# A change to a kernel

A Trainium2 kernel in Tile for eight cores. Each change is traced through the code before it is run; then its result is given, and at the end why.

## The inputs

From the reference program:

~~~python
D_MODEL = 1024
BATCH = 1
SEQ = 512
DEPTH = 1
ML_HEADS = 4
ML_HEAD_DIM = 128
ML_WIDTH = ML_HEADS * ML_HEAD_DIM
ML_CHUNK = 64
CONV_WIDTH = 4
AT_HEADS = 8
AT_HEAD_DIM = 64
AT_WIDTH = AT_HEADS * AT_HEAD_DIM
MIX_WIDTH = ML_WIDTH + AT_WIDTH
MOBA_BLOCK = 256
MOBA_TOPK = 3
MOBA_QCHUNK = 64
EPS = 1e-6
PROJ_SIZES = (2 * ML_WIDTH, ML_WIDTH, ML_WIDTH, ML_WIDTH, ML_HEADS, ML_HEADS, AT_WIDTH, AT_WIDTH, AT_WIDTH, AT_WIDTH)
PROJ_WIDTH = 4 * ML_WIDTH + ML_WIDTH + 2 * ML_HEADS + 4 * AT_WIDTH
kernel_name = 'hybrid_mlstm_moba_alibi'
_drawn_inputs = setup_float32
def setup_float32(seed: int = 0) -> dict:
    key = jax.random.key(0)
    ks = jax.random.split(key, 12)
    f32 = jnp.float32
    x = jax.random.normal(ks[0], (BATCH, SEQ, D_MODEL), f32)
    norm_w = 1.0 + 0.05 * jax.random.normal(ks[1], (DEPTH, D_MODEL), f32)
    w_in = jax.random.normal(ks[2], (DEPTH, D_MODEL, PROJ_WIDTH), f32) * D_MODEL ** -0.5
    b_igate = 0.1 * jax.random.normal(ks[3], (DEPTH, ML_HEADS), f32)
    b_fgate = jnp.linspace(3.0, 6.0, ML_HEADS, dtype=f32)[None, :] + 0.1 * jax.random.normal(ks[4], (DEPTH, ML_HEADS), f32)
    conv_w = jax.random.normal(ks[5], (DEPTH, CONV_WIDTH, 2 * ML_WIDTH), f32) * CONV_WIDTH ** -0.5
    conv_b = 0.02 * jax.random.normal(ks[6], (DEPTH, 2 * ML_WIDTH), f32)
    mlstm_norm_w = 1.0 + 0.05 * jax.random.normal(ks[7], (DEPTH, ML_WIDTH), f32)
    q_norm_w = 1.0 + 0.05 * jax.random.normal(ks[8], (DEPTH, AT_HEAD_DIM), f32)
    k_norm_w = 1.0 + 0.05 * jax.random.normal(ks[9], (DEPTH, AT_HEAD_DIM), f32)
    w_out = jax.random.normal(ks[10], (DEPTH, MIX_WIDTH, D_MODEL), f32) * MIX_WIDTH ** -0.5
    return {'x': x, 'norm_w': norm_w, 'w_in': w_in, 'b_igate': b_igate, 'b_fgate': b_fgate,
            'conv_w': conv_w, 'conv_b': conv_b, 'mlstm_norm_w': mlstm_norm_w,
            'q_norm_w': q_norm_w, 'k_norm_w': k_norm_w, 'w_out': w_out}
def setup_float32(seed=0):
    import zlib
    import numpy as np
    out = dict(_drawn_inputs(seed))
    spreads = {}
    factors = {'b_igate': 200.0, 'conv_b': 7.187, 'mlstm_norm_w': 3.007, 'q_norm_w': 8.0, 'k_norm_w': 8.0}
    for name, (base, spread) in spreads.items():
        noise = np.random.default_rng([zlib.crc32(name.encode()), seed]).standard_normal(out[name].shape)
        drawn = base * np.exp(spread * noise) if base else spread * noise
        out[name] = __import__('jax').numpy.asarray(drawn.astype(out[name].dtype))
    for name, factor in factors.items():
        out[name] = (out[name] * factor).astype(out[name].dtype)
    return out
def setup_inputs():
    return {k: jnp.asarray(v).astype(jnp.bfloat16) for k, v in setup_float32(0).items()}
~~~

## The kernel

This version passes the check below.

~~~python
import concourse.bass as bass
from concourse import mybir
from concourse.replica_groups import get_cc_xor_peer_info
BF = mybir.dt.bfloat16
F32 = mybir.dt.float32
OP = mybir.AluOpType
AF = mybir.ActivationFunctionType
ET = mybir.EngineType
NEG = -1e30
EPS = 1e-6
LNEXP = "natural_log_exp_and_others"
EXPTANH = "exp_and_others"
def input_shard_spec():
    return {}
def _bc(col, n):
    return col.unsqueeze(2).broadcast_to([128, col.shape[1], n])
class _Arm:
    def __init__(self, tc, sb, ps, C, ins, pid):
        self.tc, self.nc, self.sb, self.psp, self.C, self.ins, self.pid = tc, tc.nc, sb, ps, C, ins, pid
    def ps(self, shape, dt, name):
        return self.psp.tile(shape, dt, name=name, tag="b", bufs=6)
    def t(self, shape, dt, name):
        return self.sb.tile(shape, dt, name=name)
    def warm(self, n, w=512):
        for _ in range(n):
            self.nc.tensor.matmul(self.C["pw"][:, 0:w], self.C["ones"][:], self.C["wz"][:, 0:w], start=True, stop=True)
    def level(self, n):
        for _ in range(n):
            self.nc.vector.memset(self.C["junk"][:], 0.0)
    def cols(self, rows, n, name):
        nc = self.nc
        pv = self.ps([128, n], BF, "p" + name)
        nc.tensor.transpose(pv[:], rows[0:n, :], self.C["ident"][0:n, 0:n])
        c = self.t([128, n], F32, name)
        nc.vector.tensor_copy(c[:], pv[:])
        return c
    def front(self):
        nc, C, xt = self.nc, self.C, self.C["xt"]
        xT = self.xT = self.t([128, 8, 512], BF, "xT")
        ss = self.ss = self.t([128, 4], F32, "ss")
        ja = self.t([128, 1024], BF, "ja")
        jd = self.t([128, 1024], BF, "jd")
        self.warm(3)
        nw = self.cols(C["rows"], 8, "nwc")
        def square(i, eng):
            if eng == 0:
                nc.scalar.activation(ja[:], xt[:, i, :], AF.Square, accum_out=ss[:, i:i + 1])
            else:
                nc.vector.tensor_tensor_reduce(jd[:], xt[:, i, :], xt[:, i, :], 1.0, 0.0, OP.mult, OP.add, ss[:, i:i + 1])
        square(0, 0)
        square(1, 1)
        for hf in range(2):
            pts = [self.ps([128, 4, 256], BF, f"pt{hf}{b}") for b in range(2)]
            blocks = [(pts[k % 2][:, k // 2, :], k % 2) for k in range(8)]
            for u in range(2):
                for k in (range(8) if u == 0 else (0, 2, 4, 6, 1, 3, 5, 7)):
                    nc.tensor.transpose(blocks[k][0][:, u * 128:(u + 1) * 128], xt[:, 2 * hf + u, k * 128:(k + 1) * 128], C["ident"][:])
            for k in range(8):
                dst, (src, eng) = xT[:, k, hf * 256:(hf + 1) * 256], blocks[k]
                if eng == 0:
                    nc.scalar.mul(dst, src, nw[:, k:k + 1])
                else:
                    nc.vector.tensor_scalar_mul(dst, src, nw[:, k:k + 1])
        self.warm(2)
        square(2, 0)
        square(3, 1)
        L = self.t([128, 4], F32, "L")
        rs = self.rs = self.t([128, 4], F32, "rs")
        nc.scalar.activation(L[:], ss[:], AF.Ln, bias=C["eps"][:], scale=1.0 / 1024)
        nc.scalar.activation(rs[:], L[:], AF.Exp, scale=-0.5)
    def halve(self):
        hrs = self.t([128, 4], F32, "hrs")
        self.nc.gpsimd.tensor_scalar_mul(hrs[:], self.rs[:], 0.5)
        return hrs
    def arm(self, sb, pid):
        self.sb, self.pid = sb, pid
        return self
    def proj_cm(self, w, name, p=None, step=512):
        p = self.ps([128, 512], F32, name) if p is None else p
        for a in range(0, 512, step):
            for k in range(8):
                self.nc.tensor.matmul(p[:, a:a + step], w[:, k, :], self.xT[:, k, a:a + step], start=(k == 0), stop=(k == 7))
        return p
    def proj_tm(self, w, i, n, name, p=None):
        p = self.ps([128, n], F32, name)[:] if p is None else p
        for k in range(8):
            self.nc.tensor.matmul(p, self.xT[:, k, i * 128:(i + 1) * 128], w[:, k, :], start=(k == 0), stop=(k == 7))
        return p
    def finish(self, y, i, scale, eng):
        nc = self.nc
        pt = self.ps([128, 128], BF, "pty")
        nc.tensor.transpose(pt[:], y, self.C["ident"][:])
        dst = self.C["send"][:, i // 2, i % 2, :, :]
        src = pt[:].unsqueeze(1).broadcast_to([128, 4, 128])
        if eng == 0:
            nc.scalar.mul(dst, src, scale)
        else:
            nc.vector.tensor_scalar_mul(dst, src, scale)
def _mlstm(A, load_wout):
    tc, nc, C, ins, pid = A.tc, A.nc, A.C, A.ins, A.pid
    w_in = ins["w_in"]
    def sect(off):
        return w_in[0, :, bass.ds(pid * 128 + off, 128)].rearrange("(k p) c -> p k c", p=128)
    wv = A.t([128, 8, 136], BF, "wv")
    wq = A.t([128, 8, 128], BF, "wq")
    wk = A.t([128, 8, 128], BF, "wk")
    woz = A.t([128, 8, 256], BF, "woz")
    cb = A.t([1, 2, 128], BF, "cb")
    gb = A.t([128, 8], BF, "gb")
    rows = A.t([8, 128], BF, "rowsm")
    nwm = A.t([128, 1], BF, "nwm")
    for u in range(0, 8, 4):
        nc.sync.dma_start(out=wq[:, u:u + 4, :], in_=sect(0)[:, u:u + 4, :])
    nc.sync.dma_start(out=rows[0:8, :], in_=ins["conv_w"][0].rearrange("t (a c) -> a t c", a=2)[:, :, bass.ds(pid * 128, 128)])
    nc.sync.dma_start(out=wk[:], in_=sect(512))
    nc.sync.dma_start(out=wv[:, :, 0:128], in_=sect(1024))
    nc.sync.dma_start(out=wv[:, :, 128:136], in_=w_in[0, :, 2560:2568].rearrange("(k p) c -> p k c", p=128))
    nc.sync.dma_start(out=gb[:, 0:4], in_=ins["b_igate"][0:1, :].broadcast_to([128, 4]))
    nc.sync.dma_start(out=gb[:, 4:8], in_=ins["b_fgate"][0:1, :].broadcast_to([128, 4]))
    nc.sync.dma_start(out=cb[:], in_=ins["conv_b"][0:1, :].rearrange("o (h c) -> o h c", h=2)[:, :, bass.ds(pid * 128, 128)])
    nc.sync.dma_start(out=nwm[:], in_=ins["mlstm_norm_w"][0, bass.ds(pid * 128, 128)].rearrange("(p o) -> p o", o=1))
    nc.sync.dma_start(out=woz[:, :, 0:128], in_=sect(1536))
    nc.sync.dma_start(out=woz[:, :, 128:256], in_=sect(2048))
    load_wout(0, pid)
    ident, ones, identF, onesF, trilF, zer = (C[n] for n in ("ident", "ones", "identF", "onesF", "trilF", "zer"))
    vb = A.t([128, 4, 129], BF, "vb")
    nc.gpsimd.memset(vb[:, :, 128:129], 1.0)
    xps = [A.t([128, 516], BF, f"xp{n}") for n in range(2)]
    for n in range(2):
        nc.gpsimd.memset(xps[n][:, 0:4], 0.0)
    rs = A.rs
    wq4 = A.t([128, 1], F32, "wq4")
    dg = A.t([128, 8, 128], BF, "dg")
    pq = A.proj_cm(wq, "pq", C["pf0"], 256)
    cols = A.cols(rows, 8, "mc")
    for n in range(8):
        nc.gpsimd.tensor_scalar_mul(dg[:, n, :], ident[:], cols[:, n:n + 1])
    hrs = A.halve()
    nc.gpsimd.tensor_scalar_mul(wq4[:], nwm[:], 0.25)
    dgR = A.t([128, 2, 4, 128], BF, "dgR")
    nc.vector.tensor_mul(dgR[:, 0], ident[:].unsqueeze(1).broadcast_to([128, 4, 128]), _bc(rs[:], 128))
    def rest(i):
        nc.vector.scalar_tensor_tensor(dgR[:, 1, i, :], ident[:], rs[:, i:i + 1], dgR[:, 0, i, :], OP.mult, OP.subtract)
    for i in range(4):
        rest(i)
    pk = A.proj_cm(wk, "pk")
    g = A.t([128, 2, 4], F32, "g")
    gbd = gb[:].rearrange("p (a b) -> p a b", a=2)[:, :, bass.ds(pid, 1)].rearrange("p a b -> p (a b)")
    nf = A.t([128, 4], F32, "nf")
    gi, gf = g[:, 0, :], g[:, 1, :]
    for i in range(4):
        pv = A.proj_tm(wv, i, 136, "pvt")
        gd = pv[:, 128:136].rearrange("p (a b) -> p a b", a=2)[:, :, bass.ds(pid, 1)].rearrange("p a b -> p (a b)")
        nc.vector.scalar_tensor_tensor(g[:, :, i], gd, rs[:, i:i + 1], gbd, OP.mult, OP.add)
        if i == 3:
            nc.vector.scalar_tensor_tensor(nf[:], gf, -1.0, gf, OP.mult, OP.max)
            nc.scalar.activation(nf[:], nf[:], AF.Exp, scale=-1.0)
            nc.scalar.activation(nf[:], nf[:], AF.Ln, bias=1.0)
        else:
            nc.scalar.mul(vb[:, i, 0:128], pv[:, 0:128], rs[:, i:i + 1])
        if i == 0:
            pR = A.ps([128, 512], F32, "pR")
            for u in range(2):
                nc.tensor.matmul(pR[:], ones[:], dgR[:, u].rearrange("p a b -> p (a b)"), start=(u == 0), stop=(u == 1))
            rsb = A.t([128, 512], F32, "rsb")
            nc.scalar.copy(rsb[:], pR[:])
        elif i < 3:
            nc.vector.tensor_mul(xps[i - 1][:, 4:516], (pq if i == 1 else pk)[:], rsb[:])
    lf = A.t([128, 4], F32, "lf")
    nc.vector.scalar_tensor_tensor(lf[:], gf, 0.0, nf[:], OP.min, OP.subtract)
    lc = A.t([128, 4], F32, "lc")
    nc.vector.tensor_tensor_scan(lc[:], lf[:], zer[:, 0:4], 0.0, OP.add, OP.add)
    nc.scalar.mul(vb[:, 3, 0:128], pv[:, 0:128], rs[:, 3:4])
    nc.scalar.preload_act_table_set(EXPTANH)
    bc = A.t([128, 4], F32, "bc")
    ac = A.t([128, 4], F32, "ac")
    dgA = A.t([128, 4, 128], BF, "dgA")
    def cumsum():
        pb = A.ps([128, 4], F32, "pb")
        nc.tensor.matmul(pb[:], trilF[:], lf[:], start=True, stop=False)
        nc.tensor.matmul(pb[:], onesF[:], lc[:], start=False, stop=True)
        nc.vector.tensor_copy(bc[:], pb[:])
        nc.vector.tensor_sub(ac[:], gi, bc[:])
        nc.vector.tensor_mul(dgA[:], ident[:].unsqueeze(1).broadcast_to([128, 4, 128]), _bc(ac[:], 128))
    W = [A.t([128, 512 - 128 * j], F32, f"W{j}") for j in range(4)]
    def weights(j):
        nc.scalar.activation(W[j][:], M[:, 128 * j:512], AF.Exp, bias=ac[:, j:j + 1], scale=-1.0)
        nc.gpsimd.affine_select(W[j][:, 0:128], W[j][:, 0:128], pattern=[[1, 128]], compare_op=OP.is_ge, fill=0.0, base=0, channel_multiplier=-1)
    def conv(n, between=None):
        pc = A.ps([128, 512], F32, f"pc{n}")
        nc.tensor.matmul(pc[:], cb[:, n, :], C["orow"][:], start=True, stop=False)
        for t in range(4):
            if t == 1 and between:
                between()
            nc.tensor.matmul(pc[:], dg[:, 4 * n + t, :], xps[n][:, 1 + t:513 + t], start=False, stop=(t == 3))
        e = A.t([128, 512], F32, f"e{n}")
        nc.scalar.activation(e[:], pc[:], AF.Tanh, scale=0.5)
        s = A.t([128, 512], BF, f"s{n}")
        def silu():
            nc.vector.scalar_tensor_tensor(s[:], e[:], 1.0, pc[:], OP.add, OP.mult)
            return s
        return silu
    E = A.t([128, 4], F32, "E")
    M = A.t([128, 512], BF, "M")
    qc = conv(0)
    kc1 = conv(1, cumsum)
    qT = qc()
    pA = A.ps([128, 512], F32, "pA")
    nc.tensor.matmul(pA[:], ones[:], dgA[:].rearrange("p a b -> p (a b)"), start=True, stop=True)
    nc.vector.tensor_tensor_scan(M[:], pA[:], zer[:], 0.0, OP.max, OP.max)
    kT = kc1()
    def floor():
        for j in range(4):
            nc.tensor.matmul(C["pw"][:, j:j + 1], M[0:1, 128 * j:128 * j + 128], ones[0:1, 0:1], start=True, stop=True)
        nc.vector.tensor_add(E[:], C["pw"][:, 0:4], bc[:])
    th = A.t([128, 4, 256], F32, "th")
    zs = A.t([128, 4, 128], F32, "zs")
    hs = A.t([128, 4, 128], F32, "hs")
    pz = []
    def gates(i):
        if i < 2:
            p = A.ps([128, 256], F32, "poz")[:]
        else:
            p = C["pf0"][:, (i - 2) * 256:(i - 1) * 256]
        A.proj_tm(woz, i, 256, "poz", p)
        nc.scalar.activation(th[:, i, :], p, AF.Tanh, scale=hrs[:, i:i + 1])
        pz.append(p)
    def silu(i):
        nc.vector.scalar_tensor_tensor(zs[:, i, :], th[:, i, 128:256], 1.0, pz[i][:, 128:256], OP.add, OP.mult)
    P, pS = [], []
    def score(j):
        n = 512 - 128 * j
        p = A.ps([128, 512], F32, f"pS{j}")
        nc.tensor.matmul(p[:, 0:n], kT[:, 128 * j:128 * j + 128], qT[:, 128 * j:512], start=True, stop=True)
        pS.append(p)
        P.append(A.t([128, n], BF, f"P{j}"))
    def decay(j, a, b):
        nc.vector.scalar_tensor_tensor(P[j][:, a:b], pS[j][:, a:b], 0.25 * 128 ** -0.5, W[j][:, a:b], OP.mult, OP.mult)
    pns = []
    def context(h):
        pn = A.ps([128, 2, 129], F32, f"pn{h}")
        for i in range(2 * h, 2 * h + 2):
            for j in range(i + 1):
                nc.tensor.matmul(pn[:, i % 2, :], P[j][:, 128 * (i - j):128 * (i - j) + 128], vb[:, j, :], start=(j == 0), stop=(j == i))
        pns.append(pn)
    d = A.t([128, 4], F32, "d")
    s2 = A.t([128, 4], F32, "s2")
    r = A.t([128, 4], F32, "r")
    sl = [slice(0, 2), slice(2, 4)]
    def head(h):
        nc.vector.scalar_tensor_tensor(hs[:, sl[h], :], th[:, sl[h], 0:128], 1.0, pns[h][:, :, 0:128], OP.add, OP.mult)
    def norm(h):
        den = pns[h][:, :, 128:129].rearrange("p a b -> p (a b)")
        nc.vector.scalar_tensor_tensor(d[:, sl[h]], den, -1.0, E[:, sl[h]], OP.mult, OP.max)
        sq = A.t([128, 2, 128], F32, f"sq{h}")
        nc.vector.tensor_tensor_reduce(sq[:, 0, :], hs[:, 2 * h, :], hs[:, 2 * h, :], 1.0 / 512, 0.0, OP.mult, OP.add, s2[:, 2 * h:2 * h + 1])
        nc.vector.tensor_max(d[:, sl[h]], d[:, sl[h]], den)
        nc.vector.tensor_tensor_reduce(sq[:, 1, :], hs[:, 2 * h + 1, :], hs[:, 2 * h + 1, :], 1.0 / 512, 0.0, OP.mult, OP.add, s2[:, 2 * h + 1:2 * h + 2])
        nc.vector.scalar_tensor_tensor(d[:, sl[h]], d[:, sl[h]], EPS, d[:, sl[h]], OP.mult, OP.mult)
        nc.vector.tensor_add(s2[:, sl[h]], s2[:, sl[h]], d[:, sl[h]])
        nc.gpsimd.tensor_tensor(out=r[:, sl[h]], in0=s2[:, sl[h]], in1=C["nhalf"][:], op=OP.pow)
        nc.gpsimd.tensor_mul(r[:, sl[h]], r[:, sl[h]], rs[:, sl[h]])
    def scaled(i):
        y = A.t([128, 128], BF, f"y{i}")
        nc.vector.scalar_tensor_tensor(y[:], hs[:, i, :], r[:, i:i + 1], zs[:, i, :], OP.mult, OP.mult)
        return y
    weights(0)
    weights(1)
    gates(0)
    gates(1)
    floor()
    weights(2)
    weights(3)
    nc.scalar.activation(E[:], E[:], AF.Exp, scale=-1.0)
    nc.gpsimd.tensor_scalar_min(E[:], E[:], 1e18)
    for j in range(4):
        score(j)
    gates(2)
    decay(0, 0, 256)
    decay(1, 0, 384)
    silu(0)
    silu(1)
    context(0)
    decay(0, 256, 512)
    decay(2, 0, 256)
    head(0)
    norm(0)
    decay(3, 0, 128)
    gates(3)
    context(1)
    ys = [scaled(0), scaled(1)]
    A.finish(ys[0][:], 0, wq4[:], 1)
    A.finish(ys[1][:], 1, wq4[:], 1)
    head(1)
    norm(1)
    silu(2)
    silu(3)
    ys += [scaled(2), scaled(3)]
    A.warm(2)
    A.finish(ys[2][:], 2, wq4[:], 0)
    A.finish(ys[3][:], 3, wq4[:], 1)
def _attn(A, load_wout):
    tc, nc, C, ins, pid = A.tc, A.nc, A.C, A.ins, A.pid
    w_in = ins["w_in"]
    def sect(off):
        return w_in[0, :, bass.ds(pid * 128 + (off - 512), 128)].rearrange("(k p) c -> p k c", p=128)
    wt = {n: A.t([128, 8, 128], BF, "aw" + n) for n in "qk"}
    wvz = A.t([128, 8, 256], BF, "awvz")
    rows = A.t([2, 128], BF, "rowsa")
    for u in range(0, 8, 4):
        nc.sync.dma_start(out=wt["q"][:, u:u + 4, :], in_=sect(2568)[:, u:u + 4, :])
    nc.sync.dma_start(out=wt["k"][:], in_=sect(3080))
    for u in range(2):
        nc.sync.dma_start(out=rows[0:1, u * 64:u * 64 + 64], in_=ins["q_norm_w"][0:1, :])
        nc.sync.dma_start(out=rows[1:2, u * 64:u * 64 + 64], in_=ins["k_norm_w"][0:1, :])
    nc.sync.dma_start(out=wvz[:, :, 0:128], in_=sect(3592))
    nc.sync.dma_start(out=wvz[:, :, 128:256], in_=sect(4104))
    load_wout(1, pid - 4)
    ident, ones = C["ident"], C["ones"]
    slope = A.t([128, 8], F32, "slope")
    for hd in range(8):
        nc.gpsimd.memset(slope[:, hd:hd + 1], 2.0 ** -(hd + 1))
    sl = slope[:, bass.ds(pid * 2 - 8, 2)]
    half = A.t([128, 2], F32, "half")
    nc.gpsimd.memset(half[:], 0.0)
    nc.gpsimd.memset(half[0:64, 0:1], 1.0)
    nc.gpsimd.memset(half[64:128, 1:2], 1.0)
    blk = A.t([128, 128], BF, "blk")
    nc.gpsimd.memset(blk[:], 0.0)
    nc.gpsimd.memset(blk[0:64, 0:64], 1.0 / 64)
    nc.gpsimd.memset(blk[64:128, 64:128], 1.0 / 64)
    va = A.t([128, 4, 2, 65], BF, "va")
    nc.gpsimd.memset(va[:, :, :, 64:65], 1.0)
    kr = A.t([128, 512], F32, "kr")
    nc.gpsimd.iota(kr[:], pattern=[[1, 512]], base=0, channel_multiplier=0, allow_small_or_imprecise_dtypes=True)
    kc = A.t([128, 4], F32, "kc")
    nc.gpsimd.iota(kc[:], pattern=[[128, 4]], base=0, channel_multiplier=1, allow_small_or_imprecise_dtypes=True)
    sls = A.t([128, 2], F32, "sls")
    nc.gpsimd.tensor_copy(sls[:], sl)
    al, bk = [], []
    for hd in range(2):
        a = A.t([128, 512], F32, f"al{hd}")
        nc.gpsimd.tensor_scalar_mul(a[:], kr[:], sls[:, hd:hd + 1])
        al.append(a)
        b = A.t([128, 4], F32, f"bk{hd}")
        nc.gpsimd.tensor_scalar_mul(b[:], kc[:], sls[:, hd:hd + 1])
        bk.append(b)
    rs = A.rs
    hrs = A.halve()
    em = A.t([128, 4], F32, "em")
    nc.vector.tensor_scalar(em[:], A.ss[:], EPS / 1024, EPS * EPS, OP.mult, OP.add)
    dE = A.t([128, 4, 128], BF, "dE")
    for i in range(4):
        nc.vector.tensor_scalar_mul(dE[:, i, :], ident[:], em[:, i:i + 1])
    nident = A.t([128, 128], BF, "nident")
    nc.gpsimd.tensor_scalar_mul(nident[:], ident[:], -1.0)
    qz = A.t([128, 2, 512], BF, "qz")
    kT = A.t([128, 512], BF, "kTa")
    zs = []
    def square(n, p):
        s = A.t([128, 512], BF, "sq" + n)
        nc.scalar.activation(s[:], p[:], AF.Square)
        return s
    def value(i):
        p = A.proj_tm(wvz, i, 256, "apv")
        src = p[:, 0:128].rearrange("p (a b) -> p a b", a=2)
        if i == 0:
            nc.vector.tensor_scalar_mul(va[:, i, :, 0:64], src, rs[:, i:i + 1])
        else:
            nc.scalar.mul(va[:, i, :, 0:64], src, rs[:, i:i + 1])
        t = A.t([128, 128], F32, f"ath{i}")
        z = A.t([128, 128], F32, f"azs{i}")
        def gate():
            nc.scalar.activation(t[:], p[:, 128:256], AF.Tanh, scale=hrs[:, i:i + 1])
            return close
        def close():
            nc.vector.scalar_tensor_tensor(z[:], t[:], 1.0, p[:, 128:256], OP.add, OP.mult)
            nc.gpsimd.tensor_scalar_mul(z[:], z[:], hrs[:, i:i + 1])
        zs.append(z)
        return gate
    pq = A.proj_cm(wt["q"], "apq", C["pf0"], 256)
    sq = square("q", pq)
    cols = A.cols(rows, 2, "ac2")
    A.level(17)
    wc = A.t([128, 1], F32, "wc")
    nc.gpsimd.tensor_scalar(wc[:], cols[:, 0:1], cols[:, 1:2], 0.125, OP.mult, OP.mult)
    nc.gpsimd.tensor_scalar_mul(half[:], half[:], wc[:])
    pk = A.proj_cm(wt["k"], "apk")
    sk = square("k", pk)
    mx = A.t([128, 2, 4], F32, "mx")
    dm = A.t([128, 2, 4, 128], BF, "dm")
    junk2 = A.t([128, 512], BF, "junk2")
    Ps = {}
    def rowmax(hd, i):
        n = 128 * (i + 1)
        pS = A.ps([128, 512], F32, "pSa")
        nc.tensor.matmul(pS[:, 0:n], qz[:, hd, 128 * i:n], kT[:, 0:n], start=True, stop=False)
        nc.tensor.matmul(pS[:, n - 128:n], ident[:], C["maskQ"][:], start=False, stop=True)
        nc.vector.tensor_tensor_reduce(junk2[:, 0:n], pS[:, 0:n], al[hd][:, 0:n], 1.0, -3e38, OP.add, OP.max, mx[:, hd, i:i + 1])
    def diag(hd):
        for i in range(4):
            nc.scalar.mul(dm[:, hd, i, :], nident[:], mx[:, hd, i:i + 1])
    def scaled(hd):
        nc.vector.scalar_tensor_tensor(qz[:, hd, :], pq[:], half[:, hd:hd + 1], rq[:], OP.mult, OP.mult)
    def sums(n, s):
        pss = A.ps([128, 512], F32, "pss" + n)
        nc.tensor.matmul(pss[:], ones[:], dE[:].rearrange("p a b -> p (a b)"), start=True, stop=False)
        nc.tensor.matmul(pss[:], blk[:], s[:], start=False, stop=True)
        r = A.t([128, 512], F32, "r" + n)
        nc.scalar.activation(r[:], pss[:], AF.Ln)
        nc.scalar.activation(r[:], r[:], AF.Exp, scale=-0.5)
        return r
    rq = sums("q", sq)
    rk = sums("k", sk)
    nc.scalar.preload_act_table_set(EXPTANH)
    scaled(0)
    nc.vector.tensor_mul(kT[:], pk[:], rk[:])
    g0 = value(0)
    g1 = value(1)
    z0 = g0()
    z1 = g1()
    rowmax(0, 0)
    rowmax(0, 1)
    scaled(1)
    rowmax(0, 2)
    rowmax(0, 3)
    z0()
    diag(0)
    g2 = value(2)
    z1()
    rowmax(1, 0)
    rowmax(1, 1)
    z2 = g2()
    rowmax(1, 2)
    rowmax(1, 3)
    z2()
    diag(1)
    def probs(hd, j):
        n = 512 - 128 * j
        pT = A.ps([128, 512], F32, "pTa")
        nc.tensor.matmul(pT[:, 0:n], kT[:, 128 * j:128 * j + 128], qz[:, hd, 128 * j:512], start=True, stop=False)
        nc.tensor.matmul(pT[:, 0:128], ident[:], C["maskT"][:], start=False, stop=False)
        nc.tensor.matmul(pT[:, 0:n], ones[:], dm[:, hd, j:4, :].rearrange("p a b -> p (a b)"), start=False, stop=True)
        pe = A.t([128, n], BF, f"pe{hd}{j}")
        nc.scalar.activation(pe[:], pT[:, 0:n], AF.Exp, bias=bk[hd][:, j:j + 1])
        Ps[hd, j] = pe
    def context(i):
        po = A.ps([128, 2, 65], F32, "apo")
        for hd in range(2):
            for j in range(i + 1):
                nc.tensor.matmul(po[:, hd, :], Ps[hd, j][:, 128 * (i - j):128 * (i - j) + 128], va[:, j, hd, :], start=(j == 0), stop=(j == i))
        rc = A.t([128, 2], F32, f"rc{i}")
        nc.vector.reciprocal(rc[:], po[:, :, 64:65].rearrange("p a b -> p (a b)"))
        y = A.t([128, 128], BF, f"ay{i}")
        for hd in range(2):
            nc.vector.scalar_tensor_tensor(y[:, hd * 64:hd * 64 + 64], po[:, hd, 0:64], rc[:, hd:hd + 1], zs[i][:, hd * 64:hd * 64 + 64], OP.mult, OP.mult)
        return y
    def leave(i, y):
        A.finish(y[:], i, 1.0, int(i < 3))
    probs(0, 0)
    probs(0, 1)
    g3 = value(3)
    z3 = g3()
    z3()
    probs(1, 0)
    probs(1, 1)
    probs(0, 2)
    y0 = context(0)
    probs(0, 3)
    y1 = context(1)
    leave(0, y0)
    probs(1, 2)
    leave(1, y1)
    probs(1, 3)
    y2 = context(2)
    y3 = context(3)
    A.warm(2)
    leave(2, y2)
    A.warm(2)
    leave(3, y3)
    A.warm(1)
def kernel(tc, ins, outs):
    nc = tc.nc
    x, out = ins["x"], outs[0]
    grp = [list(range(8))]
    engines = {ET.PE, ET.Activation, ET.DVE, ET.Pool}
    with tc.sbuf_pool(name="main", bufs=1) as pool, tc.psum_pool(name="pf", bufs=1) as pfp, tc.psum_pool(name="pm", bufs=1) as pm:
        C = {}
        xt = C["xt"] = pool.tile([128, 4, 1024], BF, name="xt")
        for i in range(4):
            nc.sync.dma_start(out=xt[:, i, :], in_=x[0, i * 128:(i + 1) * 128, :])
        rows = C["rows"] = pool.tile([8, 128], BF, name="rows")
        nc.scalar.dma_start(out=rows[:], in_=ins["norm_w"][0, :].rearrange("(r c) -> r c", c=128))
        nc.scalar.preload_act_table_set(LNEXP)
        send = C["send"] = pool.tile([128, 2, 2, 4, 128], BF, name="send")
        recv = pool.tile([128, 2, 8, 128], BF, name="recv")
        full = pool.tile([128, 2, 2, 4, 256], BF, name="full")
        xres = pool.tile([128, 2, 256], BF, name="xres")
        wout = pool.tile([128, 8, 256], BF, name="wout")
        pf = [pfp.tile([128, 512], F32, name=f"pf{u}") for u in range(2)]
        C["pf0"], C["pw"] = pf[0], pf[1]
        C["junk"] = pool.tile([1, 1], F32, name="junk")
        staged = pool.tile([128, 256], BF, name="staged")
        def const(name, shape, dt):
            C[name] = pool.tile(shape, dt, name=name)
            return C[name]
        ones = const("ones", [128, 128], BF)
        nc.vector.memset(ones[:], 1.0)
        wz = const("wz", [128, 512], BF)
        nc.vector.memset(wz[:], 0.0)
        onesF = const("onesF", [128, 128], F32)
        nc.vector.memset(onesF[:], 1.0)
        identF = const("identF", [128, 128], F32)
        nc.gpsimd.affine_select(identF[:], onesF[:], pattern=[[1, 128]], compare_op=OP.is_equal, fill=0.0, base=0, channel_multiplier=-1)
        zer = const("zer", [128, 512], F32)
        nc.vector.memset(zer[:], 0.0)
        eps = const("eps", [128, 1], F32)
        nc.vector.memset(eps[:], EPS)
        nhalf = const("nhalf", [128, 2], F32)
        nc.vector.memset(nhalf[:], -0.5)
        ident = const("ident", [128, 128], BF)
        nc.vector.tensor_copy(ident[:], identF[:])
        orow = const("orow", [1, 512], BF)
        nc.vector.memset(orow[:], 1.0)
        trilF = const("trilF", [128, 128], F32)
        nc.gpsimd.affine_select(trilF[:], zer[:, 0:128], pattern=[[1, 128]], compare_op=OP.is_ge, fill=-1.0, base=0, channel_multiplier=-1)
        maskT = const("maskT", [128, 128], BF)
        nc.gpsimd.affine_select(maskT[:], zer[:, 0:128], pattern=[[1, 128]], compare_op=OP.is_ge, fill=NEG, base=0, channel_multiplier=-1)
        maskQ = const("maskQ", [128, 128], BF)
        nc.gpsimd.affine_select(maskQ[:], zer[:, 0:128], pattern=[[-1, 128]], compare_op=OP.is_ge, fill=NEG, base=0, channel_multiplier=1)
        def load_wout(t, q):
            nc.sync.dma_start(out=wout[:], in_=ins["w_out"][0, :, bass.ds(q * 256, 256)].rearrange("(r p) c -> p r c", p=128))
            xv = xt[:].rearrange("p (h t) c -> t p h c", t=2)
            nc.gpsimd.tensor_copy(xres[:], xv[t][:, :, bass.ds(q * 256, 256)])
        probe = pool.tile([128, 8, 8], BF, name="probe")
        with tc.collective(replica_groups=grp, shared_outs=[recv[:, 0], recv[:, 1], full[:], probe[:]], sems=11) as cc:
            s_y, s_o, s_p = cc.sems[0:4], cc.sems[4:8], cc.sems[8:9]
            s_l = cc.sems[9:11]
            def first():
                cc.remote_dma_broadcast_einops(probe[:], wz[:, 0:8], remote_sem=s_p[0], repeat="R p c -> S p R c")
            def post(h):
                for arm in tc.SwitchCoreId([ET.Pool], n=128):
                    inc = cc.remote_dma_broadcast_einops(recv[:, h], send[:, h].rearrange("p t q c -> p (t q) c"), remote_sem=s_y[2 * h + arm.logical % 8 // 4], rearrange="R p S c -> S p R c", local_sem=s_l[h])
                    assert inc == 16
            incs = {}
            first()
            with tc.manual_schedule(engines=engines):
                pid = nc.partition_id()
                A = _Arm(tc, pool, pm, C, ins, pid)
                A.front()
            with tc.If(pid < 4) as cmp:
                with tc.sbuf_pool(name="sm", bufs=1) as sb:
                    with tc.manual_schedule(engines=engines):
                        _mlstm(A.arm(sb, nc.s_assert_within(pid, 0, 3)), load_wout)
            with cmp.Else():
                with tc.sbuf_pool(name="sa", bufs=1) as sb:
                    with tc.manual_schedule(engines=engines):
                        _attn(A.arm(sb, nc.s_assert_within(pid, 4, 7)), load_wout)
            post(0)
            post(1)
            with tc.manual_schedule(engines=engines):
                def product(h, role):
                    cc.wait_inc(s_y[2 * h + role], 8, acquire=[recv[:, h, 4 * role:4 * role + 4]])
                    for r in range(4 * role, 4 * role + 4):
                        nc.tensor.matmul(pf[h][:, 0:256], recv[:, h, r, :], wout[:, r, :], start=False, stop=(r == 3))
                for h in range(2):
                    nc.tensor.matmul(pf[h][:, 0:256], ident[:], xres[:, h, :], start=True, stop=False)
                    product(h, 1)
                    product(h, 0)
                    mine = full[:, h, 0, 0, :]
                    if h == 0:
                        nc.vector.tensor_copy(mine, pf[h][:, 0:256])
                    else:
                        nc.scalar.copy(mine, pf[h][:, 0:256])
                    for arm in tc.SwitchCoreId([ET.Pool], n=128):
                        rank = arm.logical % 8
                        if rank == 0:
                            continue
                        to = get_cc_xor_peer_info(arm.logical, rank)
                        if h == 0 and rank >= 4:
                            nc.gpsimd.tensor_copy(staged[:], mine)
                        cc.remote_dma(full[:, h, rank // 4, rank % 4, :], staged[:] if h == 0 and rank >= 4 else mine, remote_sem=s_o[2 * h + rank // 4], pid=to.peer_pid, routing_id=to.peer_routing_id, dma_engine_mask=to.peer_dma_mask)
                        incs[rank] = bin(to.peer_dma_mask).count("1")
            for h in range(2):
                cc.wait_inc(s_l[h], nc.gpsimd.remote_dma_broadcast_local_sem_inc, acquire_for_writing=[send[:, h]], block_collective=True)
            cc.wait_inc(s_p[0], 16, acquire=[probe[:]])
            ov = out[0, :, :].rearrange("(h t p) c -> h t p c", p=128, h=2)
            with tc.If(pid == 0):
                for h in range(2):
                    for t in range(2):
                        cc.wait_inc(s_o[2 * h + t], sum(incs[r] for r in range(4 * t + (t == 0), 4 * t + 4)), acquire=[full[:, h, t]])
                        nc.sync.dma_start(out=ov[h, t], in_=full[:, h, t].rearrange("p q c -> p (q c)"))
~~~

## The check

Each version is built for the chip and then run in the instruction-level simulator with its race detector on. The run must end, and the outputs must be finite and agree with the reference within bounds. A version can fail by a data race, a semaphore race, a deadlock, NaN or inf, wrong values, a read of memory that it has not written, or a refusal by the build. The simulator fills memory that was never written with NaN and refuses most reads of bytes that still belong to an earlier tile. Tile gives a tile its slot at its first write; tiles of one tag take their slots in the order in which the code first writes them, while other ready work may be reordered; a deadlock over slots is found when the kernel is built.

## Change 1, to the kernel above

~~~diff
--- before.py
+++ after.py
@@ -227,6 +227,7 @@
         pz.append(p)
     def silu(i):
         nc.vector.scalar_tensor_tensor(zs[:, i, :], th[:, i, 128:256], 1.0, pz[i][:, 128:256], OP.add, OP.mult)
+        nc.gpsimd.tensor_scalar_mul(zs[:, i, :], zs[:, i, :], rs[:, i:i + 1])
     P, pS = [], []
     def score(j):
         n = 512 - 128 * j
@@ -259,7 +260,6 @@
         nc.vector.scalar_tensor_tensor(d[:, sl[h]], d[:, sl[h]], EPS, d[:, sl[h]], OP.mult, OP.mult)
         nc.vector.tensor_add(s2[:, sl[h]], s2[:, sl[h]], d[:, sl[h]])
         nc.gpsimd.tensor_tensor(out=r[:, sl[h]], in0=s2[:, sl[h]], in1=C["nhalf"][:], op=OP.pow)
-        nc.gpsimd.tensor_mul(r[:, sl[h]], r[:, sl[h]], rs[:, sl[h]])
     def scaled(i):
         y = A.t([128, 128], BF, f"y{i}")
         nc.vector.scalar_tensor_tensor(y[:], hs[:, i, :], r[:, i:i + 1], zs[:, i, :], OP.mult, OP.mult)
@@ -282,19 +282,19 @@
     silu(1)
     context(0)
     decay(0, 256, 512)
+    head(0)
     decay(2, 0, 256)
-    head(0)
     norm(0)
     decay(3, 0, 128)
     gates(3)
     context(1)
+    silu(2)
+    silu(3)
+    head(1)
+    norm(1)
     ys = [scaled(0), scaled(1)]
     A.finish(ys[0][:], 0, wq4[:], 1)
     A.finish(ys[1][:], 1, wq4[:], 1)
-    head(1)
-    norm(1)
-    silu(2)
-    silu(3)
     ys += [scaled(2), scaled(3)]
     A.warm(2)
     A.finish(ys[2][:], 2, wq4[:], 0)
@@ -356,7 +356,7 @@
     nc.gpsimd.tensor_scalar_mul(nident[:], ident[:], -1.0)
     qz = A.t([128, 2, 512], BF, "qz")
     kT = A.t([128, 512], BF, "kTa")
-    zs = []
+    zs = A.t([128, 4, 128], F32, "azs")
     def square(n, p):
         s = A.t([128, 512], BF, "sq" + n)
         nc.scalar.activation(s[:], p[:], AF.Square)
@@ -364,19 +364,16 @@
     def value(i):
         p = A.proj_tm(wvz, i, 256, "apv")
         src = p[:, 0:128].rearrange("p (a b) -> p a b", a=2)
-        if i == 0:
-            nc.vector.tensor_scalar_mul(va[:, i, :, 0:64], src, rs[:, i:i + 1])
-        else:
-            nc.scalar.mul(va[:, i, :, 0:64], src, rs[:, i:i + 1])
         t = A.t([128, 128], F32, f"ath{i}")
-        z = A.t([128, 128], F32, f"azs{i}")
         def gate():
+            if i < 3:
+                nc.scalar.mul(va[:, i, :, 0:64], src, rs[:, i:i + 1])
             nc.scalar.activation(t[:], p[:, 128:256], AF.Tanh, scale=hrs[:, i:i + 1])
             return close
         def close():
-            nc.vector.scalar_tensor_tensor(z[:], t[:], 1.0, p[:, 128:256], OP.add, OP.mult)
-            nc.gpsimd.tensor_scalar_mul(z[:], z[:], hrs[:, i:i + 1])
-        zs.append(z)
+            if i == 3:
+                nc.vector.tensor_scalar_mul(va[:, i, :, 0:64], src, rs[:, i:i + 1])
+            nc.vector.scalar_tensor_tensor(zs[:, i, :], t[:], 1.0, p[:, 128:256], OP.add, OP.mult)
         return gate
     pq = A.proj_cm(wt["q"], "apq", C["pf0"], 256)
     sq = square("q", pq)
@@ -397,9 +394,11 @@
         nc.tensor.matmul(pS[:, 0:n], qz[:, hd, 128 * i:n], kT[:, 0:n], start=True, stop=False)
         nc.tensor.matmul(pS[:, n - 128:n], ident[:], C["maskQ"][:], start=False, stop=True)
         nc.vector.tensor_tensor_reduce(junk2[:, 0:n], pS[:, 0:n], al[hd][:, 0:n], 1.0, -3e38, OP.add, OP.max, mx[:, hd, i:i + 1])
-    def diag(hd):
-        for i in range(4):
+    def diag(hd, i, eng):
+        if eng == 0:
             nc.scalar.mul(dm[:, hd, i, :], nident[:], mx[:, hd, i:i + 1])
+        else:
+            nc.gpsimd.tensor_scalar_mul(dm[:, hd, i, :], nident[:], mx[:, hd, i:i + 1])
     def scaled(hd):
         nc.vector.scalar_tensor_tensor(qz[:, hd, :], pq[:], half[:, hd:hd + 1], rq[:], OP.mult, OP.mult)
     def sums(n, s):
@@ -419,22 +418,6 @@
     g1 = value(1)
     z0 = g0()
     z1 = g1()
-    rowmax(0, 0)
-    rowmax(0, 1)
-    scaled(1)
-    rowmax(0, 2)
-    rowmax(0, 3)
-    z0()
-    diag(0)
-    g2 = value(2)
-    z1()
-    rowmax(1, 0)
-    rowmax(1, 1)
-    z2 = g2()
-    rowmax(1, 2)
-    rowmax(1, 3)
-    z2()
-    diag(1)
     def probs(hd, j):
         n = 512 - 128 * j
         pT = A.ps([128, 512], F32, "pTa")
@@ -444,41 +427,59 @@
         pe = A.t([128, n], BF, f"pe{hd}{j}")
         nc.scalar.activation(pe[:], pT[:, 0:n], AF.Exp, bias=bk[hd][:, j:j + 1])
         Ps[hd, j] = pe
-    def context(i):
-        po = A.ps([128, 2, 65], F32, "apo")
-        for hd in range(2):
-            for j in range(i + 1):
-                nc.tensor.matmul(po[:, hd, :], Ps[hd, j][:, 128 * (i - j):128 * (i - j) + 128], va[:, j, hd, :], start=(j == 0), stop=(j == i))
-        rc = A.t([128, 2], F32, f"rc{i}")
-        nc.vector.reciprocal(rc[:], po[:, :, 64:65].rearrange("p a b -> p (a b)"))
-        y = A.t([128, 128], BF, f"ay{i}")
-        for hd in range(2):
-            nc.vector.scalar_tensor_tensor(y[:, hd * 64:hd * 64 + 64], po[:, hd, 0:64], rc[:, hd:hd + 1], zs[i][:, hd * 64:hd * 64 + 64], OP.mult, OP.mult)
-        return y
-    def leave(i, y):
-        A.finish(y[:], i, 1.0, int(i < 3))
+    def context(h):
+        po = A.ps([128, 2, 2, 65], F32, "apo")
+        for i in range(2 * h, 2 * h + 2):
+            for hd in range(2):
+                for j in range(i + 1):
+                    nc.tensor.matmul(po[:, i % 2, hd, :], Ps[hd, j][:, 128 * (i - j):128 * (i - j) + 128], va[:, j, hd, :], start=(j == 0), stop=(j == i))
+        t = A.t([128, 4, 64], F32, f"at{h}")
+        for u in range(2):
+            i = 2 * h + u
+            nc.vector.scalar_tensor_tensor(t[:, 2 * u:2 * u + 2, :], po[:, u, :, 0:64], hrs[:, i:i + 1], zs[:, i, :].rearrange("p (a b) -> p a b", a=2), OP.mult, OP.mult)
+        rc = A.t([128, 4], F32, f"rc{h}")
+        nc.vector.reciprocal(rc[:], po[:, :, :, 64:65].rearrange("p a b c -> p (a b c)"))
+        y = A.t([128, 4, 64], BF, f"ay{h}")
+        nc.vector.tensor_mul(y[:], t[:], _bc(rc[:], 64))
+        return [y[:, 2 * u:2 * u + 2, :].rearrange("p a b -> p (a b)") for u in range(2)]
+    rowmax(0, 0)
+    rowmax(0, 1)
+    diag(0, 0, 0)
+    diag(0, 1, 0)
+    scaled(1)
+    rowmax(0, 2)
+    rowmax(0, 3)
+    z0()
+    diag(0, 2, 0)
+    diag(0, 3, 0)
+    g2 = value(2)
+    z1()
+    rowmax(1, 0)
+    rowmax(1, 1)
+    z2 = g2()
+    for i in range(3):
+        diag(1, i, 1)
     probs(0, 0)
+    rowmax(1, 2)
     probs(0, 1)
+    rowmax(1, 3)
+    z2()
+    probs(0, 2)
     g3 = value(3)
+    probs(0, 3)
     z3 = g3()
+    diag(1, 3, 0)
     z3()
     probs(1, 0)
     probs(1, 1)
-    probs(0, 2)
-    y0 = context(0)
-    probs(0, 3)
-    y1 = context(1)
-    leave(0, y0)
+    ys = context(0)
     probs(1, 2)
-    leave(1, y1)
     probs(1, 3)
-    y2 = context(2)
-    y3 = context(3)
-    A.warm(2)
-    leave(2, y2)
-    A.warm(2)
-    leave(3, y3)
-    A.warm(1)
+    A.finish(ys[0], 0, 1.0, 1)
+    A.finish(ys[1], 1, 1.0, 1)
+    ys = context(1)
+    A.finish(ys[0], 2, 1.0, 0)
+    A.finish(ys[1], 3, 1.0, 1)
 def kernel(tc, ins, outs):
     nc = tc.nc
     x, out = ins["x"], outs[0]
~~~

### Trace

1. The diff, in order.
 - `silu(i)`: adds an in-place Pool multiply of `zs[:, i, :]` by `rs[:, i:i+1]`.
 - `norm(h)`: drops the Pool `tensor_mul` of `r` by `rs`.
 - mLSTM tail: `head(0)` moves before `decay(2, 0, 256)`; `silu(2)`, `silu(3)`, `head(1)`, `norm(1)` move before `scaled(0)`.
 - Attention `zs`: a list of four tiles becomes one tile "azs" [128, 4, 128] F32.
 - `value`: the `va` write moves into `gate` (i < 3, ScalarE) or `close` (i == 3, VectorE); the Pool multiply by `hrs` goes.
 - `diag`: takes one column `i` and an engine, ScalarE or Pool, writing `dm[:, hd, i, :]` from `mx[:, hd, i:i+1]`.
 - The main attention sequence is reordered around `rowmax`, `diag` and `probs`.
 - `context(h)`: handles two row blocks in one PSUM tile [128, 2, 2, 65], with new tiles `at{h}`, `rc{h}`, `ay{h}`.
 - The closing `warm` calls and `leave` are removed.

2. mLSTM scaling. Before, `y = hs * (r*rs) * zs`; now `y = hs * r * (zs*rs)`, the same product. Does anything else read `r` or `zs`? Only `scaled`. The Pool operands `zs` and `rs` are both in SBUF, which is legal. `silu(0)` and `silu(1)` stand before `scaled(0)`, and `silu(2)` and `silu(3)` before `scaled(2)`. Each `zs` column is therefore written by VectorE, then multiplied by Pool, then read by VectorE, with dependencies Tile tracks. This closes.

3. mLSTM order. `head(0)` reads `pns[0]`, appended by `context(0)` two calls earlier, and `th` columns 0 and 1 from `gates(0)` and `gates(1)`. `context(1)` needs P0 in full, P1 columns 0 to 383, P2 to 255 and P3 to 127. `decay(0, 256, 512)`, `decay(2, 0, 256)` and `decay(3, 0, 128)` all precede it. `head(1)` follows `context(1)`, and `gates(3)` fills `th[:, 3]` and `pz[3]` before `silu(3)`. In PSUM, `poz` 0 and 1 plus four `pS` tiles make six. `silu(0)` and `silu(1)` end the two `poz` tiles before `pn0` is first written, so a slot exists. Nothing fails here.

4. Attention `value`. For i = 0, 1 the calls `g0()` and `g1()` write `va[:, 0]` and `va[:, 1]`; `g2()` writes `va[:, 2]`; `z3()` writes `va[:, 3]`. `context(0)` reads `va` 0 and 1 and `context(1)` reads 0 to 3, both after `z3()`. The ones column comes from the earlier memset of `va[:, :, :, 64:65]`. The factor `hrs` dropped from `close` returns in `context` as the scalar of `po * hrs * zs`, so each term is scaled once. Values agree.

5. `context(h)`. The tile is 2·2·65·4 = 1040 bytes, within a 2 KiB bank. Is accumulation broken by four groups in one bank? For h = 1 the groups run (i=2, hd=0) j = 0 to 2, (2,1), (3,0) j = 0 to 3, (3,1), each finished before the next `start=True`. The Trainium skill's page "PSUM — Partial Sum Buffer" says such a start clears bits, not data, over the bank; the finished groups keep their data. The VectorE instructions take one PSUM input each. `rc` is [128, 4], and `_bc(rc[:], 64)` is [128, 4, 64], matching `t`. `finish` receives a [128, 128] view. The order (u, hd) is the same in `t`, `rc` and `y`. This holds.

6. The reordered sequence, head 0. `rowmax(0,0)` and `rowmax(0,1)` write `mx[:, 0, 0]` and `mx[:, 0, 1]`; `diag(0,0,0)` and `diag(0,1,0)` read them. `rowmax(0,2)` and `rowmax(0,3)` precede `diag(0,2,0)` and `diag(0,3,0)`. `probs(0,0)` reads `dm[:, 0, 0:4, :]`, all four written. The first four trips are in order.

7. Head 1. The printed lines run `rowmax(1, 0)`, `rowmax(1, 1)`, `z2 = g2()`, `for i in range(3): diag(1, i, 1)`, `probs(0, 0)`, `rowmax(1, 2)`. By hand:
 - i = 0 reads `mx[:, 1, 0:1]`, written by `rowmax(1, 0)`.
 - i = 1 reads `mx[:, 1, 1:2]`, written by `rowmax(1, 1)`.
 - i = 2 reads `mx[:, 1, 2:3]`. Who has written that column?

 `mx = A.t([128, 2, 4], F32, "mx")` receives no memset. Its only writer is the accumulator output in `rowmax`, `mx[:, hd, i:i + 1]`. For hd = 1, i = 2 that call stands after the loop and after `probs(0, 0)`. No later `diag(1, 2, ...)` exists; only `diag(1, 3, 0)` follows.

8. Could Tile put the write first? The read comes first in the code, so the dependency it records is write-after-read: `rowmax(1, 2)`'s reduction waits for the Pool multiply. Reordering of ready work respects that edge, so the access is ordered and is not a race. The tile has its slot since `rowmax(0, 0)`, but the 4 bytes per partition of column (1, 2) were never written. In the simulator they hold NaN. If the read went through, the multiply `nident * mx` would put NaN throughout `dm[:, 1, 2, :]`, since 0 times NaN is NaN. `probs(1, 0)`, `probs(1, 1)` and `probs(1, 2)` would add that to the scores.

9. PSUM slots around this point. `apv2` stays live from `value(2)` to `z2()`, while `pSa` and `pTa` tiles come and go: `rowmax(1,0)`, `rowmax(1,1)`, `probs(0,0)`, `rowmax(1,2)`, `probs(0,1)`, `rowmax(1,3)`. That is six later tiles before `z2()`. Does the sixth need `apv2`'s slot? Slots come from a free pool, and the transient tiles of `rowmax(1,0)` and `rowmax(1,1)` end at their VectorE reductions, earlier in order. A strict rotation would make this a cycle, but the printed lines do not show one. It remains a lesser risk.

10. Pool `diag`: `nident`, `mx` and `dm` are all in SBUF, so the operands are legal. SBUF growth is small: `azs` replaces four tiles of the same total size, and `at`, `rc` and `ay` are a few KiB at most.

11. Weighing. The read of `mx[:, 1, 2:3]` ahead of its only writer is certain on every schedule, on cores 4 to 7. NaN in the output would be its consequence, met later than the read itself. A slot deadlock at build is possible only under rotation. The forecast is a failure by a read of memory that was never written.

Verdict before the run: it reads memory that it has not written, or goes out of bounds (chance of passing: 3 in 100).

### Result

The version read memory that it had not written, or went out of bounds.

~~~text
concourse.bass_interp.WorkerFailure: Worker process crashed during simulation: 5 (exit code 1), 6 (exit code 1), 7 (exit code 1), 8 (exit code 1)
Worker 5 raised RuntimeError: Attempt to read data for sbuf tensor mx_683 (id: 111) accessed memory that's uninitialized
(The other workers' errors are in this exception's `raised`, and on stderr.)
~~~

## Trying a fix

Step 7 found this fault: worker 5's uninitialized sbuf tensor mx_683 is the tile mx, read by the new loop's diag(1, 2, 1) before rowmax(1, 2). The repair moves that one call behind its writer; presetting mx would only hide a wrong maximum.

~~~diff
--- before.py
+++ after.py
@@ -458,8 +458,9 @@
     rowmax(1, 1)
     z2 = g2()
-    for i in range(3):
+    for i in range(2):
         diag(1, i, 1)
     probs(0, 0)
     rowmax(1, 2)
+    diag(1, 2, 1)
     probs(0, 1)
     rowmax(1, 3)
~~~

All eight diag calls now follow their rowmax, and probs(1, 0) still comes after diag(1, 3, 0). The moved call is Pool work on SBUF and adds no PSUM tile. A slot deadlock would need strict rotation, with rowmax(1, 3) waiting for the third apv tile; with a free pool few tiles are live there. The new context views and its four groups in one bank have not yet run, which is a small remaining risk. Chance of passing: 88 in 100.

The patched version passed the check.

The run confirms the order of `rowmax(1, 2)` and `diag(1, 2, 1)`, and that the build finds no slot deadlock; the patched version was not run on a chip. The patch cures the fault and keeps all three calls on Pool. It gives up only the place of `diag(1, 2, 1)` ahead of `probs(0, 0)`. Moving `rowmax(1, 2)` up before the loop would also put the writer first, but was not tried.

## Why change 1 failed

The rule is the stated check: a version can fail by a read of memory that it has not written, and here the simulator refused the read of `mx`. Before the change, `diag(1)` read all four columns of its head in one call that stood after `rowmax(1, 3)`, so each column had been written.

A chip, not run, would use whatever bytes lay there as the softmax offset of that row block. By the code, a stale value close enough to the row's true maximum cancels against the denominator `po[:, :, :, 64:65]`; one far from it or NaN would spoil the result, so harm is possible though not on every run.

The trace in hindsight. The forecast of the failure was right. Step 7 decided it, by running the `diag` loop by hand; step 8 correctly turned the later write into an ordered write-after-read.

Step 3 is false in one place: "`context(1)` needs P0 in full, P1 columns 0 to 383". With i = 2 and 3 it reads P0 columns 256 to 511 and P1 columns 128 to 383; the P2 and P3 ranges are right, and the conclusion stands.

Step 5 says that the VectorE instructions take one PSUM input each. The closing `nc.vector.tensor_mul(y[:], t[:], _bc(rc[:], 64))` takes none, so the limit of one is kept all the same.

Step 9 left a slot deadlock open, on a guess about rotation. Its count of six tiles is right. The patched version keeps that order of tiles and passes, which settles the doubt for the build.

To carry over. When reads of parts of a tile are moved among the calls that fill it, list the writer of each part and check that it stands before the read of that part.
